# A change to a kernel

A Trainium2 kernel in Tile for eight cores. Each change is traced through the code before it is run; then its result is given, and at the end why.

## The inputs

From the reference program:

~~~python
D_MODEL = 1024
BATCH = 1
SEQ = 1024
DEPTH = 2
N_MIXERS = 2
N_RET_LAYERS = (DEPTH + N_MIXERS - 1) // N_MIXERS
N_NA_LAYERS = DEPTH // N_MIXERS
MIX_WIDTH = D_MODEL
MEM_LEN = 256
MEM_HEADS = 4
MEM_WIDTH = D_MODEL // 4
MEM_HEAD_DIM = MEM_WIDTH // MEM_HEADS
TOK_WIDTH = MIX_WIDTH - MEM_WIDTH
RET_HEADS = 6
RET_HEAD_DIM = TOK_WIDTH // RET_HEADS
RET_CHUNK = 128
RET_ROPE_BASE = 10000.0
GN_EPS = 1e-5
NA_HEADS = 12
NA_HEAD_DIM = TOK_WIDTH // NA_HEADS
GRID_W = 64
NA_WIN_R = 8
NA_WIN_C = 16
NA_QB = 16
NA_KB = 32
FFN_HIDDEN = ((8 * D_MODEL + 3 * 256 - 1) // (3 * 256)) * 256
EPS = 1e-6
kernel_name = "hybrid_retention_natten_memory_encoder"
_drawn_inputs = setup_float32
def setup_float32(seed: int = 0) -> dict:
    key = jax.random.key(0)
    ks = jax.random.split(key, 16)
    f32 = jnp.float32
    x = jax.random.normal(ks[0], (BATCH, SEQ, D_MODEL), f32)
    mem = jax.random.normal(ks[1], (BATCH, MEM_LEN, D_MODEL), f32)
    norm_g = 1.0 + 0.02 * jax.random.normal(ks[2], (DEPTH, 4, D_MODEL), f32)
    mem_norm_g = 1.0 + 0.02 * jax.random.normal(ks[3], (D_MODEL,), f32)
    mem_w_kv = jax.random.normal(ks[4], (D_MODEL, 2 * MEM_WIDTH), f32) * D_MODEL ** -0.5
    ret_w_in = jax.random.normal(ks[5], (N_RET_LAYERS, D_MODEL, 4 * TOK_WIDTH + MEM_WIDTH), f32) * D_MODEL ** -0.5
    ret_w_out = jax.random.normal(ks[6], (N_RET_LAYERS, MIX_WIDTH, D_MODEL), f32) * MIX_WIDTH ** -0.5
    ret_gn_g = 1.0 + 0.02 * jax.random.normal(ks[7], (N_RET_LAYERS, TOK_WIDTH), f32)
    ret_gn_b = 0.02 * jax.random.normal(ks[8], (N_RET_LAYERS, TOK_WIDTH), f32)
    base = jnp.log(-jnp.log(1.0 - 2.0 ** (-5.0 - jnp.arange(RET_HEADS, dtype=f32))))
    ret_decay = base[None, None, :] + 0.05 * jax.random.normal(ks[9], (N_RET_LAYERS, 2, RET_HEADS), f32)
    na_w_in = jax.random.normal(ks[10], (N_NA_LAYERS, D_MODEL, 3 * TOK_WIDTH + MEM_WIDTH), f32) * D_MODEL ** -0.5
    na_w_out = jax.random.normal(ks[11], (N_NA_LAYERS, MIX_WIDTH, D_MODEL), f32) * MIX_WIDTH ** -0.5
    na_rpb = 0.1 * jax.random.normal(ks[12], (N_NA_LAYERS, NA_HEADS, 2 * NA_WIN_R - 1, 2 * NA_WIN_C - 1), f32)
    ffn_w_in = jax.random.normal(ks[13], (DEPTH, D_MODEL, 2 * FFN_HIDDEN), f32) * D_MODEL ** -0.5
    ffn_w_out = jax.random.normal(ks[14], (DEPTH, FFN_HIDDEN, D_MODEL), f32) * FFN_HIDDEN ** -0.5
    return {"x": x, "mem": mem, "norm_g": norm_g, "mem_norm_g": mem_norm_g, "mem_w_kv": mem_w_kv,
            "ret_w_in": ret_w_in, "ret_w_out": ret_w_out, "ret_gn_g": ret_gn_g, "ret_gn_b": ret_gn_b,
            "ret_decay": ret_decay, "na_w_in": na_w_in, "na_w_out": na_w_out, "na_rpb": na_rpb,
            "ffn_w_in": ffn_w_in, "ffn_w_out": ffn_w_out}
def setup_float32(seed=0):
    import zlib
    import numpy as np
    out = dict(_drawn_inputs(seed))
    spreads = {}
    factors = {'mem_norm_g': 8.0, 'ret_gn_g': 12.435, 'ret_gn_b': 26.221, 'na_rpb': 25.409}
    for name, (base, spread) in spreads.items():
        noise = np.random.default_rng([zlib.crc32(name.encode()), seed]).standard_normal(out[name].shape)
        drawn = base * np.exp(spread * noise) if base else spread * noise
        out[name] = __import__('jax').numpy.asarray(drawn.astype(out[name].dtype))
    for name, factor in factors.items():
        out[name] = (out[name] * factor).astype(out[name].dtype)
    return out
def setup_inputs():
    return {k: jnp.asarray(v).astype(jnp.bfloat16) for k, v in setup_float32(0).items()}
~~~

## The kernel

This version passes the check below. Parts that the changes do not touch are left out, as marked.

~~~python
import numpy as np
import ml_dtypes
import concourse.bass as bass
from concourse import mybir
from concourse.libnrt import get_dma_mask_from_physical, logical_to_physical_core_id, PhysicalAddress
from concourse.kernels.custom_comms.operand import DstId, remote_transfer
from contextlib import ExitStack
ACT = mybir.ActivationFunctionType
ALU = mybir.AluOpType
AX = mybir.AxisListType
BF = mybir.dt.bfloat16
F32 = mybir.dt.float32
NEG = -1e30
GROUPS = [list(range(8))]
NCH = 11
# ... lines 16 to 21 stand in the diff
    p = np.arange(128)
    pb = np.zeros((8, 128, 1536))
    pf = np.zeros((8, 128, 304))
    BIG = 3e38
    for r in range(8):
        P, s = r // 2, r % 2
        loc = [128 * s + p, 128 * (1 - s) + p]
        for t in range(2):
            ang = (256 * P + loc[t])[:, None] * inv[None, :]
            c, sn = np.cos(ang), np.sin(ang)
            pb[r, :, t * 128:(t + 1) * 128] = np.concatenate([c, c], 1)
            pb[r, :, 256 + t * 128:256 + (t + 1) * 128] = np.concatenate([-sn, sn], 1)
        qpos = np.concatenate(loc)
        for u in range(2):
            rel = qpos[None, :] - loc[u][:, None]
            pb[r, :, 512 + u * 256:512 + (u + 1) * 256] = np.where(rel >= 0, rel, BIG)
            pb[r, :, 1024 + u * 256:1024 + (u + 1) * 256] = np.where(rel <= 0, -rel, BIG)
        for t in range(2):
            for h in range(3):
                pf[r, :, t * 6 + h] = 255 - loc[t]
                pf[r, :, t * 6 + 3 + h] = loc[t]
        T = 256 * P + qpos
        for k in range(3):
            j = k if k < P else k + 1
            for h in range(3):
                row = k * 3 + h
                if j < P:
                    pf[r, row, 12:268] = T - (256 * j + 255)
                    pf[r, row, 268 + h] = 1
# ... lines 51 to 64 stand in the diff
                        pf[r, 32 * par + 15, col] = NEG
                    pf[r, 32 * par + 16, col] = NEG
    ident = np.eye(128)
    rbase = np.zeros((128, 6, 2, 128))
    for par in range(2):
        for v in range(2):
            o = 64 * v + 32 * par
            rbase[32 * par + 15, :, v, o:o + 31] = 1.0
            rbase[32 * par + 16, :, v, o + 31] = 1.0
    shared = np.concatenate([ident, rbase.reshape(128, 1536)], axis=1)
    band = np.zeros((64, 64, 2, 64))
    for kc in range(64):
# ... lines 77 to 87 left out
def kernel(tc, ins, outs):
# ... lines 89 to 95 left out
    V, S, G, P = nc.vector, nc.scalar, nc.gpsimd, nc.tensor
    pid = nc.partition_id()
    sd = pid % 2
    with ExitStack() as es:
        const = es.enter_context(tc.tile_pool(name="const", bufs=1))
        wpool = es.enter_context(tc.tile_pool(name="wpool", bufs=1))
        ffw = es.enter_context(tc.tile_pool(name="ffw", bufs=3))
        act = es.enter_context(tc.tile_pool(name="act", bufs=1))
        work = es.enter_context(tc.tile_pool(name="work", bufs=2))
        small = es.enter_context(tc.tile_pool(name="small", bufs=4))
        psa = es.enter_context(tc.tile_pool(name="psa", bufs=4, space=bass.MemoryType.PSUM))
        psx = {}
        def open_ps(name, bufs):
            if psx:
                psx["cm"].__exit__(None, None, None)
            psx["cm"] = tc.tile_pool(name=name, bufs=bufs, space=bass.MemoryType.PSUM)
            psx["pool"] = psx["cm"].__enter__()
        open_ps("psb", 4)
        def bank(name="bk"):
            return psa.tile([128, 512], F32, name=name, tag="a")
        def bank2(name="bk2"):
            return psx["pool"].tile([128, 512], F32, name=name, tag="b")
        def trp(name="tr", pool=None):
# ... lines 119 to 134 stand in the diff
            for arm in tc.SwitchCoreId([mybir.EngineType.Pool], n=128):
                lg = arm.logical
                r = lg % 8
                def phys(q):
                    return logical_to_physical_core_id(lg - r + q, arm.pa.node_id, trn_type="TRN2")
                for (q, src, dst) in plan(r):
                    pa = PhysicalAddress.from_phys(phys(q))
                    cc.remote_dma_fused([remote_transfer(
                        dst_ids=[DstId(rid=pa.rid, pnc=pa.pnc)],
                        dma_engine_mask=get_dma_mask_from_physical(phys(r), phys(q)),
                        remote_sem=sem.sem, src=src, dst=dst)])
                inc = sum(bin(get_dma_mask_from_physical(phys(q), phys(r))).count("1")
                          for q in range(8) for (d, _, _) in plan(q) if d == r)
                cc.wait_inc(sem, inc, acquire=acquire)
        def swap(src, dst, sem):
            send(lambda r: [(r ^ 1, src, dst)], src, sem, [dst])
        dma = nc.sync.dma_start
        xb = work.tile([128, 1024], BF, name="xb", tag="xc")
# ... lines 153 to 155 left out
        ident = sh[:]
        w0 = ins["ret_w_in"][0].rearrange("(k p) n -> p k n", p=128)
        w1 = ins["na_w_in"][0].rearrange("(k p) n -> p k n", p=128)
        def load_row(src, name, tag):
            t = work.tile([128, 1024], BF, name=name, tag=tag)
            dma(out=t[:], in_=src.partition_broadcast(128))
            return t
        def load_gr(l, i):
            return load_row(ins["norm_g"][l, i], "gr", "gr")
        def load_pg(i):
            return load_row(ins["norm_g"][i // 2, 1 + 2 * (i % 2)], "pg", "pg")
        def load_w(w, nm, base, n=384):
            t = wpool.tile([128, 8, n], BF, name="w" + nm, tag="w" + nm)
# ... lines 169 to 175 stand in the diff
        dma(out=pf[:], in_=pf_d[bass.ds(pid * 128, 128), :])
# ... lines 177 to 182 stand in the diff
        dma(out=memt[:], in_=ins["mem"][0].rearrange("(t p) d -> p t d", p=128))
        gr_mem = load_row(ins["mem_norm_g"][:], "gr", "gr")
        wkv = wpool.tile([128, 8, 2, 128], BF, name="wkv")
        for i in range(2):
            dma(out=wkv[:, :, i, :], in_=ins["mem_w_kv"].rearrange("(k p) n -> p k n", p=128)[:, :, colsl(256 * i, 128)])
        wm, _ = load_w(w0, "m", 3072, 128)
        gng = const.tile([128, 384], BF, name="gng")
        gnb = const.tile([128, 384], BF, name="gnb")
        dma(out=gng[:], in_=ins["ret_gn_g"][0, colsl(0, 384)].partition_broadcast(128))
        dma(out=gnb[:], in_=ins["ret_gn_b"][0, colsl(0, 384)].partition_broadcast(128))
        rpd = work.tile([64, 6, 2, 128], BF, name="rpd", tag="f4k")
        dma(out=rpd[:].rearrange("p h v x -> p (h v x)"), in_=sh_d[0:64, 128:1664])
# ... lines 195 to 198 left out
        band = ffw.tile([128, 32, 128], BF, name="band", tag="wi")
# ... lines 200 to 207 left out
        grs[0, 2] = load_gr(0, 2)
        def load_win(l, g0, g1):
            win = ins["ffn_w_in"][l].rearrange("(k p) n -> p k n", p=128)
            gs, ds = [], []
            for gi in range(2 * g0, min(2 * g1, NCH), 2):
                n = min(2, NCH - gi) * 128
                t = ffw.tile([128, 8, 2, 256], BF, name="wi", tag="wi")
                for gu in range(2):
                    ds.append(dma(out=t[:, :, gu, 0:n], in_=win[:, :, bass.ds(sd * 1408 + gu * 2816 + gi * 128, n)]))
                gs.append(t)
            return gs, ds
        def load_wf(l):
            wf = wpool.tile([128, NCH, 1024], BF, name="wf", tag="wf")
            src = ins["ffn_w_out"][l][bass.ds(sd * 1408, 1408), :].rearrange("(c p) n -> p c n", p=128)
            return wf, [dma(out=wf[:, a:b, :], in_=src[:, a:b, :]) for a, b in ((0, 4), (4, 8), (8, 11))]
        neghalf = const.tile([128, 1], F32, name="neghalf")
        V.memset(neghalf[:], -0.5)
        warm = const.tile([128, 1], F32, name="warm")
        S.activation(warm[:], neghalf[:], ACT.Exp)
        def rstd(ss2, eps):
            v = small.tile([128, 1], F32, name="v", tag="rs_v")
            r = small.tile([128, 1], F32, name="r", tag="rs_r")
# ... lines 230 to 256 stand in the diff
        lg = const.tile([128, 6], F32, name="lg")
        S.activation(lg[:], dec[:].rearrange("p d h -> p (d h)"), ACT.Exp)
        V.tensor_scalar(lg[:], lg[:], -1.0, None, op0=ALU.mult)
        kdec = const.tile([128, 2, 6], F32, name="kdec")
# ... lines 261 to 268 stand in the diff
                evac(t, b[:, 0:384])
        def proj_T(aT, w, nch, evac):
            for c in range(nch):
                b = bank("pT")
                for k in range(8):
                    P.matmul(b[:, 0:256], lhsT=w[:, k, c * 128:(c + 1) * 128], rhs=aT[:, :, k, :], start=(k == 0), stop=(k == 7))
                evac(c, b[:, 0:256])
        def rope_evac(o):
            def evac(t, ps):
                raw = work.tile([128, 3, 128], BF, name="raw", tag="xa", bufs=3)
                S.copy(raw[:].rearrange("p h d -> p (h d)"), ps)
                a = work.tile([128, 3, 128], BF, name="ra", tag="xb", bufs=3)
                b = work.tile([128, 3, 128], BF, name="rb", tag="xb", bufs=3)
                C = pb[:, t * 128:(t + 1) * 128].unsqueeze(1).to_broadcast([128, 3, 128])
                V.tensor_tensor(a[:], raw[:], C, op=ALU.mult)
                for (x, y) in ((0, 64), (64, 0)):
                    sn = pb[:, 256 + t * 128 + x:256 + t * 128 + x + 64].unsqueeze(1).to_broadcast([128, 3, 64])
                    V.tensor_tensor(b[:, :, x:x + 64], raw[:, :, y:y + 64], sn, op=ALU.mult)
                V.tensor_tensor(o[:, t], a[:], b[:], op=ALU.add)
            return evac
        def heads_T(src, name):
            o = act.tile([128, 3, 256], BF, name=name)
            for u in range(2):
                t = trp()
                for hh in range(3):
                    P.transpose(t[:, hh * 128:(hh + 1) * 128], src[:, u, hh, :], ident)
# ... lines 295 to 308 stand in the diff
            for hh in range(h0, h0 + n):
                for t in range(2):
                    P.matmul(b[:, (hh - h0) * 256:(hh - h0 + 1) * 256], lhsT=kr[:, t, hh, :], rhs=vfb[:, t, hh::3, :], start=(t == 0), stop=(t == 1))
            st_done = (V.tensor_copy if h0 else S.copy)(st[:, :, h0:h0 + n, :].rearrange("p d h e -> p h d e"), b[:, 0:n * 256].rearrange("p (h d e) -> p h d e", h=n, d=2))
        def state_plan(r):
            res = []
            for q in range(r % 2, 8, 2):
                if q != r:
                    slot = r // 2 if r < q else r // 2 - 1
                    res.append((q, st[:, 0 if q > r else 1].rearrange("p h e -> p (h e)"), rx[:, slot, :]))
            return res
        send(state_plan, None, cc.sems[1], [rx[:]])
        qr = work.tile([128, 2, 3, 128], BF, name="qr", tag="xc")
        proj_tok(aT, wq, rope_evac(qr))
        qT = heads_T(qr, "qT")
        kT = heads_T(kr, "kT")
        dmask = const.tile([128, 2, 3, 256], BF, name="dmask")
        for hh in range(3):
            t1 = work.tile([128, 2, 256], BF, name="t1", tag="f2k", bufs=3)
            t2 = work.tile([128, 2, 256], BF, name="t2", tag="f2k", bufs=3)
            S.activation(t1[:].rearrange("p a b -> p (a b)"), pb[:, 512:1024], ACT.Exp, scale=lg[:, hh:hh + 1])
            S.activation(t2[:].rearrange("p a b -> p (a b)"), pb[:, 1024:1536], ACT.Exp, scale=lg[:, 3 + hh:4 + hh])
            G.tensor_tensor(dmask[:, :, hh, :], t1[:], t2[:], op=ALU.add)
        lgs = small.tile([128, 6], F32, name="lgs")
        lsel = small.tile([128, 1], F32, name="lsel")
        V.tensor_tensor(lgs[:], lg[:], pf[:, 268:274], op=ALU.mult)
        V.tensor_reduce(lsel[:], lgs[:], axis=AX.X, op=ALU.add)
        c9 = const.tile([9, 256], BF, name="c9")
        S.activation(c9[:], pf[0:9, 12:268], ACT.Exp, scale=lsel[0:9, :])
        qj = act.tile([128, 3, 3, 256], BF, name="qj", tag="A")
        for j in range(3):
            for h0, n in ((0, 2), (2, 1)):
                b = bank2("cjp")
# ... lines 342 to 348 stand in the diff
            for i, (u, hh) in enumerate(items):
                P.matmul(b[:, i * 256:(i + 1) * 256], lhsT=kT[:, hh, u * 128:(u + 1) * 128], rhs=qT[:, hh, :], start=True, stop=True)
            V.scalar_tensor_tensor(osl(sT), b[:].rearrange("p (i t) -> p i t", i=2), SCALE, osl(dmask), op0=ALU.mult, op1=ALU.mult)
        scores(((0, 0), (0, 1)), lambda x: x[:, 0, 0:2, :])
        scores(((1, 0), (1, 1)), lambda x: x[:, 1, 0:2, :])
        scores(((0, 2), (1, 2)), lambda x: x[:, :, 2, :])
        g1 = act.tile([128, 2, 384], BF, name="g1")
        g2 = act.tile([128, 2, 384], BF, name="g2")
        def g_evac(t, ps):
            gt = work.tile([128, 384], F32, name="gt", tag="f2k", bufs=3)
# ... lines 359 to 370 stand in the diff
        for k in range(8):
            P.matmul(b[:, 0:256], lhsT=wkv[:, k, 0, :], rhs=mT[:, :, k, :], start=(k == 0), stop=(k == 7))
        S.copy(mk[:], b[:, 0:256])
        b = bank("mvp")
        for t in range(2):
            for k in range(8):
                P.matmul(b[:, t * 128:(t + 1) * 128], lhsT=mT[:, t, k, :], rhs=wkv[:, k, 1, :], start=(k == 0), stop=(k == 7))
        S.copy(mv[:].rearrange("p t d -> p (t d)"), b[:, 0:256])
        def mem_attention(aT, wm, dst, tpool=None):
            mq = act.tile([128, 2, 256], BF, name="mq", tag="mq")
            G.memset(mq[:], 0.0)
            def evac(c, ps):
# ... lines 383 to 385 left out
            for t in range(2):
# ... lines 387 to 389 left out
                mx = small.tile([128, 2], F32, name="mx", tag="mx")
                V.tensor_reduce(mx[:], sc[:].rearrange("p (h m) -> p h m", h=2), axis=AX.X, op=ALU.max, negate=True)
                p = work.tile([128, 2, 256], BF, name="mp", tag="xa", bufs=3)
                sm = small.tile([128, 2], F32, name="sm", tag="sm")
# ... lines 394 to 397 left out
                t_ = trp(pool=psa)
# ... lines 399 to 402 left out
                pT = work.tile([128, 512], BF, name="mpT", tag="xb", bufs=3)
# ... lines 404 to 412 left out
        for t in (1, 0):
            yp = bank2("yp")
            for hh in range(3):
# ... lines 416 to 418 left out
                for j in range(3):
                    P.matmul(yp[:, o:o + 128], lhsT=qj[:, j, hh, t * 128:(t + 1) * 128], rhs=rx[:, j, hh * 128:(hh + 1) * 128], start=False, stop=(j == 2))
            st3 = small.tile([128, 3, 6], F32, name="st3", tag="st3")
            mv3 = small.tile([128, 3, 2], F32, name="mv3", tag="mv3")
            for i in range(3):
                V.bn_stats(st3[:, i, :], yp[:, i * 128:(i + 1) * 128])
                V.bn_aggr(mv3[:, i, :], st3[:, i, :])
            ve = small.tile([128, 3], F32, name="ve", tag="ve")
            rs3 = small.tile([128, 3], F32, name="rs3", tag="rs3")
            V.tensor_scalar(ve[:], mv3[:, :, 1], 1e-5, None, op0=ALU.add)
            G.tensor_tensor(rs3[:], ve[:], neghalf[:].to_broadcast([128, 3]), op=ALU.pow)
            for i in range(3):
# ... lines 431 to 474 stand in the diff
                t_ = trp(pool=psa)
                for c in range(4):
                    P.transpose(t_[:, c * 128:(c + 1) * 128], o[:, t, c * 128:(c + 1) * 128], ident)
                (S.copy if t else V.tensor_copy)(mix[:, t].rearrange("p c t -> p (c t)"), t_[:, 0:512])
            for t in (1, 0):
                ps = [bank("wo%d" % c) for c in range(2)]
                for c in range(2):
                    for k in range(4):
# ... lines 483 to 493 stand in the diff
                w = gs[gi // 2]
                bs = []
                for gu in range(2):
                    b = bank("gu%d" % gu)
                    bs.append(b)
                    if gi == 0:
                        for t in range(2):
                            for c in range(n):
                                o = c * 256 + t * 128
                                for k in range(8):
                                    P.matmul(b[:, o:o + 128], lhsT=w[:, k, gu, c * 128:(c + 1) * 128], rhs=aT[:, t, k, :], start=(k == 0), stop=(k == 7))
                    else:
                        for c in range(n):
                            for k in range(8):
                                P.matmul(b[:, c * 256:(c + 1) * 256], lhsT=w[:, k, gu, c * 128:(c + 1) * 128], rhs=aT[:, :, k, :], start=(k == 0), stop=(k == 7))
                m = n * 256
                th = work.tile([128, 512], F32, name="th", tag="f2k", bufs=3)
                S.activation(th[:, 0:m], bs[0][:, 0:m], ACT.Tanh, scale=0.5)
                u = work.tile([128, 512], F32, name="u", tag="f2k", bufs=3)
                V.scalar_tensor_tensor(u[:, 0:m], th[:, 0:m], 1.0, bs[0][:, 0:m], op0=ALU.add, op1=ALU.mult)
                V.tensor_tensor(hT[:, gi:gi + n, :].rearrange("p c t -> p (c t)"), u[:, 0:m], bs[1][:, 0:m], op=ALU.mult)
            for t in (1, 0):
                ps = [bank("fo%d" % c) for c in range(2)]
# ... lines 517 to 525 stand in the diff
        gs += load_win(0, 2, 6)[0]
        pgs.append(load_pg(1))
        mix_out(yn, wo, 0)
        wk, _ = load_w(w1, "k", 768)
        wv, _ = load_w(w1, "v", 1536)
        wq, _ = load_w(w1, "q", 0)
        wm, _ = load_w(w1, "m", 2304, 128)
# ... lines 533 to 566 stand in the diff
        G.memset(qz[:], 0.0)
        def q_evac(c, ps):
            for o in range(2):
                S.activation(qz[64 * o:64 * o + 64, 2 * c + o, :], ps[64 * o:64 * o + 64, :], ACT.Copy, scale=0.125)
# ... lines 571 to 606 stand in the diff
            V.memset(f[:], 0.0)
        def fslot(r):
            return fins[r // 3][:, r % 3, :]
        with tc.collective(replica_groups=GROUPS, shared_outs=[f[:] for f in fins], sems=7) as c2:
            for arm in tc.SwitchCoreId([mybir.EngineType.Pool], n=128):
                lg = arm.logical
                r = lg % 8
                def phys(q):
                    return logical_to_physical_core_id(lg - r + q, arm.pa.node_id, trn_type="TRN2")
                if r:
                    pa = PhysicalAddress.from_phys(phys(0))
                    c2.remote_dma_fused([remote_transfer(
                        dst_ids=[DstId(rid=pa.rid, pnc=pa.pnc)],
                        dma_engine_mask=get_dma_mask_from_physical(phys(r), phys(0)),
                        remote_sem=c2.sems[r - 1].sem, src=hb[:], dst=fslot(r))])
                else:
                    c2.wait_entry_barrier(synchronizes=[f[:] for f in fins])
                    for q in range(1, 8):
                        m = get_dma_mask_from_physical(phys(q), phys(0))
                        c2.wait_inc(c2.sems[q - 1], bin(m).count("1"), acquire=[fslot(q)])
# ... lines 627 to 631 left out
~~~

## The check

Each version is built for the chip and then run in the instruction-level simulator with its race detector on. The run must end, and the outputs must be finite and agree with the reference within bounds. A version can fail by a data race, a semaphore race, a deadlock, NaN or inf, wrong values, a read of memory that it has not written, or a refusal by the build. The simulator fills memory that was never written with NaN and refuses most reads of bytes that still belong to an earlier tile. Tile gives a tile its slot at its first write; tiles of one tag take their slots in the order in which the code first writes them, while other ready work may be reordered; a deadlock over slots is found when the kernel is built. The race detector takes semaphore waits and drains, with what follows from them, as order. Queue order serves between TensorE's matmuls and transposes, except in the row-tile case below; on another engine it does not order a compute instruction's write after an earlier compute instruction's read, whatever the distance. It also counts as data races, when nothing orders them, two engines on one PSUM bank and 32-partition quadrant, reads included; two matmuls from different row tiles of one tiling mode into one bank and quadrant; and two Pool instructions in which different Q7 cores both read or both write the same 16 partitions, the cores being counted from each operand's start partition. A wait on an engine's compute instruction covers its earlier compute instructions. Most reads of SBUF or PSUM bytes last written under another tensor's name are refused, padding included.

## Change 1, to the kernel above

~~~diff
--- before.py
+++ after.py
@@ -16,6 +16,15 @@
 SCALE = 128 ** -0.5
 def input_shard_spec():
     return {"x": (None, ("core_a", "core_b", "hbm"), None)}
+def _kv_slots(q):
+    P, s = q // 2, q % 2
+    if P == 0:
+        return {(1, 0): 2, (1, 1): 3}
+    if P == 3:
+        return {(2, 0): 2, (2, 1): 3}
+    if s == 0:
+        return {(P - 1, 0): 5, (P - 1, 1): 2, (P + 1, 0): 3, (P + 1, 1): 4}
+    return {(P - 1, 0): 2, (P - 1, 1): 4, (P + 1, 0): 5, (P + 1, 1): 3}
 def _tables():
     half = 64
     inv = 10000.0 ** (-np.arange(half) / half)
@@ -51,14 +60,17 @@
                 else:
                     pf[r, row, 12:268] = 256 * j - T
                     pf[r, row, 268 + 3 + h] = 1
+        chunk = {0: 2 * P + s, 1: 2 * P + 1 - s}
+        for (pp, j), slot in _kv_slots(r).items():
+            chunk[slot] = 2 * pp + (s if j == 0 else 1 - s)
         for t in range(2):
-            for e in range(12):
-                b, hf, par2 = e // 4, (s if (e % 4) // 2 == 0 else 1 - s), e % 2
-                kr = 4 * (P - 1 + b) + 2 * hf + par2
+            for e in range(10):
+                slot = e // 2 if e < 8 else (5 if t == 0 else 4)
+                kr = 2 * chunk[slot] + e % 2 if slot in chunk else -1
                 for par in range(2):
                     qr = 4 * P + 2 * (s if t == 0 else 1 - s) + par
                     rs = min(max(qr - 4, 0), 8)
-                    col = 274 + t * 12 + e
+                    col = 274 + t * 10 + e
                     if rs <= kr < rs + 8:
                         pf[r, 32 * par + kr - qr + 7, col] = 1.0
                     else:
@@ -119,16 +131,22 @@
             return (pool or psx["pool"]).tile([128, 1024], BF, name=name, tag="a" if pool else "b")
         def gate(dma, after):
             tc.add_manual_dep(dma.ins, after.ins.name, mybir.DependencyInfo(mybir.DependencyClass.Sync, mybir.DependencyReason.DATA), reason="order of the loads")
+        zeros = const.tile([128, 512], BF, name="zeros")
+        V.memset(zeros[:], 0.0)
+        def keep_warm(n, after=None):
+            b = bank2("warm") if "sp" not in psx else psx["pool"].tile([128, 1024], F32, name="warm", tag="sp")
+            for _ in range(n):
+                m = P.matmul(b[:, 0:512], lhsT=zeros[:, 0:128], rhs=zeros[:], start=True, stop=True)
+                if after is not None:
+                    tc.add_manual_dep(m.ins, after.ins.name, mybir.DependencyInfo(mybir.DependencyClass.Sync, mybir.DependencyReason.DATA), reason="pace")
         def colsl(base, n):
             return bass.ds(sd * n + base, n)
         aTs = [act.tile([128, 2, 8, 128], BF, name="aT%d" % i) for i in range(2)] * 2
         rcv = [act.tile([128, 1024], BF, name="rcv%d" % i) for i in range(2)] * 2
         rx = act.tile([128, 3, 384], BF, name="rx")
-        kvp = act.tile([128, 1536], BF, name="kvp")
-        kvn = act.tile([128, 1536], BF, name="kvn")
-        V.memset(kvp[:], 0.0)
-        V.memset(kvn[:], 0.0)
-        shared_outs = [t[:] for t in aTs[:2] + rcv[:2] + [rx, kvp, kvn]]
+        kv = act.tile([128, 6, 768], BF, name="kv")
+        G.memset(kv[:, 2:6, :], 0.0)
+        shared_outs = [t[:] for t in aTs[:2] + rcv[:2] + [rx, kv]]
         cm = tc.collective(replica_groups=GROUPS, shared_outs=shared_outs, sems=12)
         cc = cm.__enter__()
         def send(plan, src, sem, acquire):
@@ -169,7 +187,6 @@
             return t, dma(out=t[:], in_=w[:, :, colsl(base, n)])
         grs = {(0, 0): load_gr(0, 0)}
         wk, _ = load_w(w0, "k", 768)
-        wv, _ = load_w(w0, "v", 1536)
         pb = const.tile([128, 1536], BF, name="pb")
         dma(out=pb[:], in_=pb_d[bass.ds(pid * 128, 128), :])
         pf = const.tile([128, 304], F32, name="pf")
@@ -177,6 +194,7 @@
         dec = const.tile([128, 2, 3], BF, name="dec")
         for d in range(2):
             dma(out=dec[:, d, :], in_=ins["ret_decay"][0, d, colsl(0, 3)].partition_broadcast(128))
+        wv, _ = load_w(w0, "v", 1536)
         wq, wq_d = load_w(w0, "q", 0)
         wg, _ = load_w(w0, "g", 2304)
         memt = work.tile([128, 2, 1024], BF, name="memt", tag="f4k")
@@ -230,27 +248,37 @@
             V.tensor_scalar(v[:], ss2[:, 0:1], ss2[:, 1:2], eps, op0=ALU.add, op1=ALU.add)
             G.tensor_tensor(r[:], v[:], neghalf[:], op=ALU.pow)
             return r
-        def sumsq(src):
+        def sumsq(src, on_act=False):
             ss2 = small.tile([128, 2], F32, name="ss2", tag="ss2")
             junk = work.tile([128, 512], BF, name="junk", tag="junk", bufs=1)
             S.activation(junk[:], src[:, 0:512], ACT.Square, scale=1.0 / 32, accum_out=ss2[:, 0:1])
-            junk2 = work.tile([128, 512], BF, name="junk2", tag="junk2", bufs=1)
-            V.tensor_tensor_reduce(junk2[:], src[:, 512:1024], src[:, 512:1024], 1.0 / 1024, 0.0, op0=ALU.mult, op1=ALU.add, accum_out=ss2[:, 1:2])
+            if on_act:
+                junk = work.tile([128, 512], BF, name="junk", tag="junk", bufs=1)
+                S.activation(junk[:], src[:, 512:1024], ACT.Square, scale=1.0 / 32, accum_out=ss2[:, 1:2])
+            else:
+                junk2 = work.tile([128, 512], BF, name="junk2", tag="junk2", bufs=1)
+                V.tensor_tensor_reduce(junk2[:], src[:, 512:1024], src[:, 512:1024], 1.0 / 1024, 0.0, op0=ALU.mult, op1=ALU.add, accum_out=ss2[:, 1:2])
             return ss2
-        def norm_T(src, gr, dst, pool=None):
-            r = rstd(sumsq(src), 1e-6)
+        def to_T(src, r, gr, dst, pool, eng=None, evacs=None):
             xn = work.tile([128, 1024], BF, name="xn", tag="xn", bufs=1)
             for c in range(2):
                 sl = slice(c * 512, (c + 1) * 512)
-                V.scalar_tensor_tensor(xn[:, sl], src[:, sl], r[:], gr[:, sl], op0=ALU.mult, op1=ALU.mult)
+                if eng is None:
+                    V.scalar_tensor_tensor(xn[:, sl], src[:, sl], r[:], gr[:, sl], op0=ALU.mult, op1=ALU.mult)
+                else:
+                    eng.scalar_tensor_tensor(xn[:, sl], src[:, sl], r[:], gr[:, sl], op0=ALU.mult, op1=ALU.mult)
                 t = trp("nt%d" % c, pool)
                 for k in range(4):
                     P.transpose(t[:, k * 128:(k + 1) * 128], xn[:, c * 512 + k * 128:c * 512 + (k + 1) * 128], ident)
-                last = (V.tensor_copy if c else S.copy)(dst[:, c * 4:c * 4 + 4, :].rearrange("p k t -> p (k t)"), t[:, 0:512])
+                last = (evacs or (S.copy, V.tensor_copy))[c](dst[:, c * 4:c * 4 + 4, :].rearrange("p k t -> p (k t)"), t[:, 0:512])
             return last
         h = act.tile([128, 1024], F32, name="h")
         aT = aTs[0]
-        done = norm_T(xb[:], grs[0, 0], aT[:, 0])
+        keep_warm(16)
+        ss2 = sumsq(xb[:])
+        msq = const.tile([128, 1], F32, name="msq")
+        V.tensor_tensor(msq[:], ss2[:, 0:1], ss2[:, 1:2], op=ALU.add)
+        done = to_T(xb[:], rstd(ss2, 1e-6), grs[0, 0], aT[:, 0], None)
         gate(wq_d, done)
         swap(aT[:, 0], aT[:, 1], cc.sems[0])
         G.tensor_copy(h[:], xb[:])
@@ -261,8 +289,8 @@
         V.tensor_tensor(kdec[:], pf[:, 0:12].rearrange("p (t x) -> p t x", t=2), lg[:].unsqueeze(1).to_broadcast([128, 2, 6]), op=ALU.mult)
         S.activation(kdec[:], kdec[:], ACT.Exp)
         V.tensor_scalar(kdec[:], kdec[:], SCALE, None, op0=ALU.mult)
-        def proj_tok(aT, w, evac):
-            for t in range(2):
+        def proj_tok(aT, w, evac, tiles=(0, 1)):
+            for t in tiles:
                 b = bank("pj")
                 for k in range(8):
                     P.matmul(b[:, 0:384], lhsT=aT[:, t, k, :], rhs=w[:, k, :], start=(k == 0), stop=(k == 7))
@@ -295,14 +323,15 @@
                 V.tensor_copy(o[:, :, u * 128:(u + 1) * 128], t[:, 0:384].rearrange("p (h t) -> p h t", h=3))
             return o
         kr = act.tile([128, 2, 3, 128], BF, name="kr")
-        proj_tok(aT, wk, rope_evac(kr))
         vb = act.tile([128, 2, 3, 128], BF, name="vb")
         vfb = act.tile([128, 2, 6, 128], BF, name="vfb", tag="B")
         def v_evac(t, ps):
             S.copy(vb[:, t].rearrange("p h d -> p (h d)"), ps)
             for d in range(2):
-                V.tensor_tensor(vfb[:, t, 3 * d:3 * d + 3, :], vb[:, t], kdec[:, t, 3 * d:3 * d + 3].unsqueeze(2).to_broadcast([128, 3, 128]), op=ALU.mult)
-        proj_tok(aT, wv, v_evac)
+                (G if d else V).tensor_tensor(vfb[:, t, 3 * d:3 * d + 3, :], vb[:, t], kdec[:, t, 3 * d:3 * d + 3].unsqueeze(2).to_broadcast([128, 3, 128]), op=ALU.mult)
+        for t in range(2):
+            proj_tok(aT, wk, rope_evac(kr), (t,))
+            proj_tok(aT, wv, v_evac, (t,))
         st = act.tile([128, 2, 3, 128], BF, name="st")
         for h0, n in ((0, 2), (2, 1)):
             b = bank2("kvp")
@@ -342,7 +371,9 @@
                 for hh in range(n):
                     r = j * 3 + h0 + hh
                     P.matmul(b[:, hh * 256:(hh + 1) * 256], lhsT=ident[0:9, r:r + 1].to_broadcast([9, 128]), rhs=c9[:], start=True, stop=True)
-                V.tensor_tensor(qj[:, j, h0:h0 + n, :], b[:, 0:n * 256].rearrange("p (h t) -> p h t", h=n), qT[:, h0:h0 + n, :], op=ALU.mult)
+                S.copy(qj[:, j, h0:h0 + n, :].rearrange("p h t -> p (h t)"), b[:, 0:n * 256])
+        for j in range(3):
+            V.tensor_tensor(qj[:, j], qj[:, j], qT[:], op=ALU.mult)
         sT = act.tile([128, 2, 3, 256], BF, name="sT", tag="C")
         def scores(items, osl):
             b = bank2("sps")
@@ -359,12 +390,28 @@
             S.activation(gt[:], ps, ACT.Tanh, scale=0.5)
             gs = work.tile([128, 384], BF, name="gs", tag="xb", bufs=3)
             V.scalar_tensor_tensor(gs[:], gt[:], 1.0, ps, op0=ALU.add, op1=ALU.mult)
-            V.scalar_tensor_tensor(g1[:, t], gs[:], 0.5, gng[:], op0=ALU.mult, op1=ALU.mult)
-            V.scalar_tensor_tensor(g2[:, t], gs[:], 0.5, gnb[:], op0=ALU.mult, op1=ALU.mult)
+            G.scalar_tensor_tensor(g1[:, t], gs[:], 0.5, gng[:], op0=ALU.mult, op1=ALU.mult)
+            G.scalar_tensor_tensor(g2[:, t], gs[:], 0.5, gnb[:], op0=ALU.mult, op1=ALU.mult)
         proj_tok(aT, wg, g_evac)
+        rsel = const.tile([128, 2, 6, 20], BF, name="rsel")
+        oneh = const.tile([64, 20], BF, name="oneh")
+        gate(G.tensor_copy(oneh[:], pf[0:64, 274:294]), st_done)
+        b = bank("rselp")
+        for hh in range(6):
+            for v in range(2):
+                P.matmul(b[:, v * 120 + hh * 20:v * 120 + (hh + 1) * 20], lhsT=rpd[:, hh, v, :], rhs=oneh[:], start=True, stop=True)
+        S.copy(rsel[:].rearrange("p v h e -> p (v h e)"), b[:, 0:240])
+        bias = act.tile([128, 6, 20, 64], BF, name="bias")
+        bflat = bias[:].rearrange("p h e k -> p (h e) k")
+        for kg in range(0, 64, 4):
+            b = bank2("bps")
+            for u in range(4):
+                kc = kg + u
+                P.matmul(b[:, u * 120:(u + 1) * 120], lhsT=band[:, kc % 32, :], rhs=rsel[:, kc // 32].rearrange("p h e -> p (h e)"), start=True, stop=True)
+            S.copy(bflat[:, :, kg:kg + 4], b[:, 0:480].rearrange("p (k n) -> p n k", k=4))
         mT = work.tile([128, 2, 8, 128], BF, name="mT", tag="f4k")
         for t in range(2):
-            norm_T(memt[:, t, :], gr_mem, mT[:, t])
+            to_T(memt[:, t, :], rstd(sumsq(memt[:, t, :], True), 1e-6), gr_mem, mT[:, t], None, G, (S.copy, S.copy))
         mk = act.tile([128, 256], BF, name="mk")
         mv = act.tile([128, 2, 128], BF, name="mv")
         b = bank("mkp")
@@ -431,44 +478,52 @@
                 V.tensor_scalar(yn[:, t, i * 128:(i + 1) * 128], yp[:, i * 128:(i + 1) * 128], mv3[:, i, 0:1], rs3[:, i:i + 1], op0=ALU.subtract, op1=ALU.mult)
             V.tensor_tensor(yn[:, t, 0:384], yn[:, t, 0:384], g1[:, t], op=ALU.mult)
             V.tensor_tensor(yn[:, t, 0:384], yn[:, t, 0:384], g2[:, t], op=ALU.add)
-        rsel = const.tile([128, 2, 6, 24], BF, name="rsel")
-        oneh = const.tile([64, 24], BF, name="oneh")
-        V.tensor_copy(oneh[:], pf[0:64, 274:298])
-        b = bank("rselp")
-        for hh in range(6):
-            for v in range(2):
-                P.matmul(b[:, v * 144 + hh * 24:v * 144 + (hh + 1) * 24], lhsT=rpd[:, hh, v, :], rhs=oneh[:], start=True, stop=True)
-        V.tensor_copy(rsel[:].rearrange("p v h e -> p (v h e)"), b[:, 0:288])
-        bias = act.tile([128, 6, 24, 64], BF, name="bias")
-        bflat = bias[:].rearrange("p h e k -> p (h e) k")
-        for i, kg in enumerate(range(0, 64, 3)):
-            b = bank("bps")
-            m = min(3, 64 - kg)
-            for u in range(m):
-                kc = kg + u
-                P.matmul(b[:, u * 144:(u + 1) * 144], lhsT=band[:, kc % 32, :], rhs=rsel[:, kc // 32].rearrange("p h e -> p (h e)"), start=True, stop=True)
-            (V.tensor_copy if i % 2 else S.copy)(bflat[:, :, kg:kg + m], b[:, 0:m * 144].rearrange("p (k n) -> p n k", k=m))
         def give(pss, i):
             sb = work.tile([128, 1024], BF, name="sb", tag="sb", bufs=1)
             S.copy(sb[:, 0:512], pss[0][:])
             V.tensor_copy(sb[:, 512:1024], pss[1][:])
             swap(sb[:], rcv[i][:], cc.sems[2 + i])
-        def take(ps, i, eps, bf_out=None):
+        def add_partner(ps, i, c):
+            P.matmul(ps[c][:], lhsT=ident, rhs=rcv[i][:, c * 512:(c + 1) * 512], start=False, stop=True)
+        def take(ps, i, eps, gr=None, dst=None, bf_out=None):
             pg = pgs[i]
             ss2 = small.tile([128, 2], F32, name="ss2", tag="ss2")
+            cz = small.tile([128, 2], F32, name="cz", tag="cz")
+            bz = small.tile([128, 2], F32, name="bz", tag="bz")
             zg = work.tile([128, 1024], F32, name="zg", tag="f4k")
-            for c in range(2):
-                P.matmul(ps[c][:], lhsT=ident, rhs=rcv[i][:, c * 512:(c + 1) * 512], start=False, stop=True)
+            sls = [slice(0, 512), slice(512, 1024)]
+            def ztimesh(c):
+                junk = work.tile([128, 512], BF, name="junk", tag="junk", bufs=1)
+                S.activation(junk[:], zg[:, sls[c]], ACT.Square, scale=1.0 / 32, accum_out=cz[:, c:c + 1])
+                junk2 = work.tile([128, 512], BF, name="junk2", tag="junk2", bufs=1)
+                V.tensor_tensor_reduce(junk2[:], zg[:, sls[c]], h[:, sls[c]], 2.0 / 1024, 0.0 if c == 0 else bz[:, 0:1], op0=ALU.mult, op1=ALU.add, accum_out=bz[:, c:c + 1])
             for c in range(2):
                 junk = work.tile([128, 512], BF, name="junk", tag="junk", bufs=1)
                 S.activation(junk[:], ps[c][:], ACT.Square, scale=1.0 / 32, accum_out=ss2[:, c:c + 1])
-                d = 1 - c
-                V.tensor_tensor(zg[:, d * 512:(d + 1) * 512], ps[d][:], pg[:, d * 512:(d + 1) * 512], op=ALU.mult)
+                z = V.tensor_tensor(zg[:, sls[c]], ps[c][:], pg[:, sls[c]], op=ALU.mult)
+                if c == 0 and bf_out is None:
+                    ztimesh(0)
+            keep_warm(4)
             r = rstd(ss2, eps)
-            dst = h if bf_out is None else bf_out
+            if bf_out is not None:
+                for c in range(2):
+                    V.scalar_tensor_tensor(bf_out[:, sls[c]], zg[:, sls[c]], r[:], h[:, sls[c]], op0=ALU.mult, op1=ALU.add)
+                return
+            keep_warm(3, z)
+            ztimesh(1)
+            u = small.tile([128, 1], F32, name="u1", tag="u1")
+            V.tensor_scalar(u[:], cz[:, 0:1], cz[:, 1:2], r[:], op0=ALU.add, op1=ALU.mult)
+            V.tensor_scalar(u[:], u[:], bz[:, 1:2], r[:], op0=ALU.add, op1=ALU.mult)
+            V.tensor_scalar(msq[:], u[:], msq[:], None, op0=ALU.add)
+            v2 = small.tile([128, 1], F32, name="v2", tag="rs_v")
+            V.tensor_scalar(v2[:], msq[:], 1e-6, None, op0=ALU.add)
+            r2 = small.tile([128, 1], F32, name="r2", tag="rs_r")
+            G.tensor_tensor(r2[:], v2[:], neghalf[:], op=ALU.pow)
             for c in range(2):
-                sl = slice(c * 512, (c + 1) * 512)
-                V.scalar_tensor_tensor(dst[:, sl], zg[:, sl], r[:], h[:, sl], op0=ALU.mult, op1=ALU.add)
+                hw = V.scalar_tensor_tensor(h[:, sls[c]], zg[:, sls[c]], r[:], h[:, sls[c]], op0=ALU.mult, op1=ALU.add)
+                if c == 0:
+                    keep_warm(4, hw)
+            to_T(h[:], r2, gr, dst, psa)
         def mix_out(o, wo, i):
             mix = work.tile([128, 2, 4, 128], BF, name="mix", tag="mix", bufs=1)
             for t in (1, 0):
@@ -483,11 +538,12 @@
                         P.matmul(ps[c][:], lhsT=mix[:, t, k, :], rhs=wo[:, k, c * 512:(c + 1) * 512], start=(k == 0), stop=(t == 1 and k == 3))
                 if t:
                     give(ps, i)
-            take(ps, i, 1e-6)
-        def ffn(l, gs, wf, bf_out=None):
+            for c in range(2):
+                add_partner(ps, i, c)
+            take(ps, i, 1e-6, grs[i // 2, 2], aTs[i + 1][:, 0])
+            swap(aTs[i + 1][:, 0], aTs[i + 1][:, 1], cc.sems[6 + i])
+        def ffn(l, gs, wf, **kw):
             aT = aTs[2 * l + 1]
-            norm_T(h[:], grs[l, 2], aT[:, 0], psa)
-            swap(aT[:, 0], aT[:, 1], cc.sems[6 + 2 * l])
             hT = act.tile([128, NCH, 256], BF, name="hT", tag="A")
             for gi in range(0, NCH, 2):
                 n = min(2, NCH - gi)
@@ -517,9 +573,12 @@
                 for c in range(2):
                     for k in range(NCH):
                         P.matmul(ps[c][:], lhsT=hT[:, k, t * 128:(t + 1) * 128], rhs=wf[:, k, c * 512:(c + 1) * 512], start=(k == 0), stop=(t == 1 and k == NCH - 1))
+                        if c == 1 and k == 6 and t == 0:
+                            add_partner(ps, 2 * l + 1, 0)
                 if t:
                     give(ps, 2 * l + 1)
-            take(ps, 2 * l + 1, 4e-6, bf_out)
+            add_partner(ps, 2 * l + 1, 1)
+            take(ps, 2 * l + 1, 4e-6, **kw)
         gs, ds = load_win(0, 0, 2)
         gate(ds[0], st_done)
         wf, _ = load_wf(0)
@@ -533,34 +592,27 @@
         wo = load_wout(ins["na_w_out"][0])
         grs[1, 0] = load_gr(1, 0)
         pgs.append(load_pg(2))
-        gs1, _ = load_win(1, 0, 2)
-        ffn(0, gs, wf)
+        ffn(0, gs, wf, gr=grs[1, 0], dst=aTs[2][:, 0])
+        aT = aTs[2]
+        swap(aT[:, 0], aT[:, 1], cc.sems[7])
         open_ps("psc", 2)
-        aT = aTs[2]
-        norm_T(h[:], grs[1, 0], aT[:, 0], psa)
-        swap(aT[:, 0], aT[:, 1], cc.sems[7])
-        kvo = act.tile([128, 1536], BF, name="kvo", tag="B")
+        psx["sp"] = True
         def k_evac(c, ps):
-            (V.tensor_copy if c == 1 else S.copy)(kvo[:, c * 256:(c + 1) * 256], ps)
+            (V.tensor_copy if c == 1 else S.copy)(kv[:, 0:2, c * 128:(c + 1) * 128], ps.rearrange("p (t x) -> p t x", t=2))
+        dones = []
+        def v1_evac(t, ps):
+            dones.append((V.tensor_copy if t else S.copy)(kv[:, t, 384:768], ps))
+        proj_tok(aT, wv, v1_evac, (0,))
         proj_T(aT, wk, 3, k_evac)
-        def v1_evac(t, ps):
-            r = (V.tensor_copy if t else S.copy)(kvo[:, 768 + t * 384:768 + (t + 1) * 384], ps)
-            dones.append(r)
-        dones = []
-        proj_tok(aT, wv, v1_evac)
+        proj_tok(aT, wv, v1_evac, (1,))
         def kv_plan(r):
-            res = []
-            if r + 2 < 8:
-                res.append((r + 2, kvo[:], kvp[:]))
-            if r - 2 >= 0:
-                res.append((r - 2, kvo[:], kvn[:]))
-            return res
-        send(kv_plan, None, cc.sems[9], [kvp[:], kvn[:]])
-        m1, ds = load_win(1, 2, 3)
+            return [(q, kv[:, j, :], kv[:, slot, :]) for q in range(r % 2, 8, 2)
+                    for (pp, j), slot in _kv_slots(q).items() if pp == r // 2]
+        send(kv_plan, None, cc.sems[9], [kv[:, 2:6, :]])
+        gs1, ds = load_win(1, 0, 3)
         gate(ds[0], dones[1])
         wf1, _ = load_wf(1)
-        m2, _ = load_win(1, 3, 6)
-        gs1 = gs1 + m1 + m2
+        gs1 += load_win(1, 3, 6)[0]
         pgs.append(load_pg(3))
         grs[1, 2] = load_gr(1, 2)
         qz = act.tile([128, 6, 256], BF, name="qz", tag="C")
@@ -571,36 +623,38 @@
         proj_T(aT, wq, 3, q_evac)
         O = act.tile([128, 2, 512], BF, name="O", tag="O")
         mem_attention(aT, wm, O[:, :, 384:512])
-        blocks = (kvp, kvo, kvn)
         for t in (1, 0):
             for hh in range(6):
                 pr = hh // 2
+                last = 5 if t == 0 else 4
                 sp = psx["pool"].tile([128, 1024], F32, name="sp", tag="sp")
-                bs = bias[:, hh, t * 12:(t + 1) * 12, :].rearrange("p e k -> p (e k)")
-                for bi in (1, 0, 2):
-                    o = bi * 256
-                    P.matmul(sp[:, o:o + 256], lhsT=ident, rhs=bs[:, o:o + 256], start=True, stop=False)
-                    P.matmul(sp[:, o:o + 256], lhsT=qz[:, hh, t * 128:(t + 1) * 128], rhs=blocks[bi][:, pr * 256:(pr + 1) * 256], start=False, stop=True)
+                bs = bias[:, hh, t * 10:(t + 1) * 10, :].rearrange("p e k -> p (e k)")
+                q_ = qz[:, hh, t * 128:(t + 1) * 128]
+                P.matmul(sp[:, 0:512], lhsT=ident, rhs=bs[:, 0:512], start=True, stop=False)
+                P.matmul(sp[:, 0:512], lhsT=q_, rhs=kv[:, 0:4, pr * 128:(pr + 1) * 128], start=False, stop=True)
+                P.matmul(sp[:, 512:640], lhsT=ident, rhs=bs[:, 512:640], start=True, stop=False)
+                P.matmul(sp[:, 512:640], lhsT=q_, rhs=kv[:, last, pr * 128:(pr + 1) * 128], start=False, stop=True)
                 mx = small.tile([128, 1], F32, name="nmx", tag="nmx")
-                V.tensor_reduce(mx[:], sp[:, 0:768], axis=AX.X, op=ALU.max, negate=True)
-                p = work.tile([128, 768], BF, name="np", tag="xa", bufs=3)
+                V.tensor_reduce(mx[:], sp[:, 0:640], axis=AX.X, op=ALU.max, negate=True)
+                p = work.tile([128, 640], BF, name="np", tag="xa", bufs=3)
                 sm = small.tile([128, 1], F32, name="nsm", tag="nsm")
-                S.activation(p[:], sp[:, 0:768], ACT.Exp, bias=mx[:], accum_out=sm[:])
+                S.activation(p[:], sp[:, 0:640], ACT.Exp, bias=mx[:], accum_out=sm[:])
                 ri = small.tile([128, 1], F32, name="nri", tag="nri")
                 V.reciprocal(ri[:], sm[:])
                 t_ = trp(pool=psa)
-                for e in range(6):
+                for e in range(5):
                     P.transpose(t_[:, e * 128:(e + 1) * 128], p[:, e * 128:(e + 1) * 128], ident)
-                pT = work.tile([128, 768], BF, name="npT", tag="xb", bufs=3)
-                V.tensor_copy(pT[:], t_[:, 0:768])
+                pT = work.tile([128, 640], BF, name="npT", tag="xb", bufs=3)
+                V.tensor_copy(pT[:], t_[:, 0:640])
                 ov = bank("ov")
-                for e in range(6):
-                    v0 = 768 + (e % 2) * 384 + hh * 64
-                    P.matmul(ov[:, 0:64], lhsT=pT[:, e * 128:(e + 1) * 128], rhs=blocks[e // 2][:, v0:v0 + 64], start=(e == 0), stop=(e == 5))
+                for e in range(5):
+                    slot = e if e < 4 else last
+                    v0 = 384 + hh * 64
+                    P.matmul(ov[:, 0:64], lhsT=pT[:, e * 128:(e + 1) * 128], rhs=kv[:, slot, v0:v0 + 64], start=(e == 0), stop=(e == 4))
                 S.activation(O[:, t, hh * 64:(hh + 1) * 64], ov[:, 0:64], ACT.Copy, scale=ri[:])
         mix_out(O, wo, 2)
         hb = work.tile([128, 1024], BF, name="hb", tag="xc")
-        ffn(1, gs1, wf1, hb)
+        ffn(1, gs1, wf1, bf_out=hb)
         cm.__exit__(None, None, None)
         fins = [wpool.tile([128, 3, 1024], BF, name="fin%d" % i, tag="w" + nm) for i, nm in enumerate("kvq")]
         for f in fins:
~~~

### Trace

1. Hunks in order.
 - `_kv_slots`: new map from (pair, half) to a slot 2..5.
 - `_tables`: `pf` columns 274.. go from 24 to 20.
 - `zeros`, `keep_warm`: PE matmuls into psb tag `b`, or psc tag `sp`.
 - `kv` [128,6,768] replaces `kvp`, `kvn`, `kvo`; the memset moves to Pool.
 - The `wv` load moves.
 - `sumsq(on_act)`, `to_T`, `msq` replace `norm_T`.
 - `proj_tok` gains `tiles`; K and V interleave; half of `vfb` goes to Pool.
 - `qj` is copied, then multiplied in place.
 - `g1`, `g2` go to Pool; `rsel` and `bias` are built earlier with 20 columns per head.
 - Memory norm runs on ACT and Pool.
 - `take` predicts the next mean square and writes the next `aT`; `add_partner` is split out; swaps on sems 6, 8 move into `mix_out`.
 - Layer 1 K/V exchange uses sem 9; the `load_win` loads are regrouped; attention uses 640 keys.

2. Slots. A chunk is 128 tokens, two grid rows. Core 0 (P=0): rows 0..3 have rs=0, so they need rows 0..7, chunks 0..3. Slots 0,1 are its own and 2,3 are pair 1. Core 2 (P=1, s=0): t=0 is chunk 2, rows 4,5, needing rows 0..8, chunks 0..4; t=1 is chunk 3, rows 6,7, needing rows 2..10, chunks 1..5. The map gives slot 5 = chunk 0, slot 2 = chunk 1, slot 3 = chunk 4, slot 4 = chunk 5. Slots 0..3 plus 5 are {2,3,1,4,0}; plus 4 are {2,3,1,4,5}. Both are exact.

3. Odd parity, core 5 (P=2, s=1): t=0 is chunk 5, needing 3..7; t=1 is chunk 4, needing 2..6. Slot 2 = (1,0) = chunk 3, slot 4 = (1,1) = chunk 2, slot 5 = (3,0) = chunk 7, slot 3 = (3,1) = chunk 6. Exact again. Core 7: rs=8, chunks 4..7, all in slots 0..3. An absent slot has `kr = -1`, below any rs, so its column takes NEG in row 15.

4. Exchange counts. `kv_plan(0)`: only q=2 has pp=0, two transfers. `kv_plan(2)`: q=0 takes (1,0),(1,1) and q=4 takes (1,0),(1,1), four transfers. Core 0 waits for core 2's two; core 2 waits for two from 0 and two from 4. `inc` sums the same plan over q, and the wait is for the full total, so no intermediate count is trusted. Sem 9 has no other use; sems 0, 1, 2..5, 6, 7, 8 are each used once.

5. Does a remote write meet the local `G.memset(kv[:, 2:6, :], 0.0)`? It precedes `cc.__enter__()`, and `kv` is in `shared_outs`. Independently, a middle core's neighbour can send layer 1 K/V only after the state exchange on sem 1 and several swaps. For edge cores slots 4,5 stay zero and are masked; 0 probability times 0 stays finite. Local evacuations touch only slots 0,1, disjoint from the incoming ones. Source and destination in one tensor is also the form of `swap(aT[:, 0], aT[:, 1], ...)`, with disjoint halves.

6. Layout. `k_evac` writes `kv[:, 0:2, c*128:...]`, [128,2,128], from a [128,256] bank viewed as (t x). V goes to 384:768, token partitions. Score matmuls: N=512 in bank 0 of `sp`, then 128 columns at 512 in bank 1; each group starts and stops within its own bank. Bias columns t*10..t*10+9 follow slots 0,1,2,3,last; the PV loop uses the same order. The reads reach only 640.

7. Bias. 6 heads × 20 = 120; `rselp` uses 240 columns, `bps` 4×120 = 480 ≤ 512. kg runs 0, 4, ..., 60, and kg=28 stays inside `kc // 32 == 0`. `oneh` reads `pf[0:64, 274:294]`, inside 304. `st_done` is assigned earlier in the code.

8. Slots of `f4k` (two): `memt`, `rpd`, then `mT`. Can `mT` wait on something behind it? `rpd` is now last read by the `rselp` matmuls, which depend on `oneh` and `st_done`, not on `mT`. The slot frees and the first `mT` write proceeds. `zg` follows after the `mkp`/`mvp` reads. Closed.

9. `wi` (three slots): `band`, two tiles, four tiles; `band` is freed earlier than before. Layer 1 takes 3+3, total 6 = ceil(11/2). The last three wait for ffn(1), which needs `grs[1, 2]`, loaded later in code. Does that block? `gr` is another tag; its load is ready work that may be placed ahead of loads lacking a slot. No tag order forces a cycle.

10. `take` arithmetic. New h = h + r·zg, so the mean square grows by r²·mean(zg²) + 2r·mean(zg·h). `cz` is the first via scale 1/32. `bz` uses 2/1024 and chains half 0 through `bz[:, 0:1]`. `u = (cz0+cz1)*r`, then `(u + bz1)*r`: exactly the growth. `msq` starts as mean x² of `xb`, which is copied into h. `ztimesh(1)` reads old h before the `hw` writes; Tile orders that write after the read. The pointer start value is a [P,1] fp32 operand; the Trainium skill allows scalar operands as an immediate or a [P,1], and two pointers in one instruction share fp32 in the `u` lines. Whether the builder takes a pointer at that place is not shown.

11. Same-engine hazards. `bz[:, 0:1]` is written by one V instruction and read as a scalar by a later one; the Trainium skill's VectorE page warns that the DRAIN does not make this safe. Tile derives the wait from tile accesses, so it is ordered.

12. PSUM in `take`. ACT squares `ps[c]` while V multiplies the same bank: a collision by the Trainium skill's PSUM page if unordered, reads included. Both access one Tile tensor, and Tile serializes same-bank pairs of two engines. At most one PSUM input per V instruction: `zg` takes `ps` and SBUF `pg`. `to_T` adds two `a` banks to the two of `ps`: four of four.

13. `add_partner(ps, 2l+1, 0)` at t=0, c=1, k=6: the c=0 loop has already issued k=0..10 with stop False, so the addition closes that bank's group. Banks of c=0 and c=1 differ. Both cores have given t=1 before waiting, so there is no mutual wait.

14. `keep_warm`: `zeros` is memset first. The outputs are never read; tiles release after the matmuls. Paced matmuls wait on `z` or `hw`, both V instructions that need nothing later on PE. With `"sp"` set after `open_ps("psc", 2)`, tiles are two banks × 2; psa 4 + 4 = 8 banks.

15. Buffers reused across layers. `rcv[0]` is rewritten by give(2), after the sem 7 swap, whose data depends on the partner's take(1) and hence its read at take(0). a1's right half is rewritten on sem 8 after the sem 4 exchange, which follows the partner's ffn(0). Ordered by data.

16. Pool operands. The new G instructions use only SBUF and start at partition 0, so each Q7 core keeps its own 16 partitions. The Trainium skill does not list `scalar_tensor_tensor` for GpSimd; refusal is a residual possibility. `qj`: `c9` is bf16 and a selecting matmul reproduces it, so the extra rounding loses nothing.

17. Weighing. No step ended in a fault. The riskiest new access is the remote write into `kv[:, 2:6]`, closed by `shared_outs` before entry and `acquire` of `kv[:, 2:6, :]`. What remains is builder acceptance of the Pool `scalar_tensor_tensor` and of the pointer start value. The forecast is a pass.

Verdict before the run: it passes the check (chance of passing: 80 in 100).

### Result

The version was refused by the build.

~~~text
ValueError: I-1216: Engine Pool is invalid for TensorScalarPtr instruction. Must be DVE. A scalar_tensor_tensor runs only on the Vector engine (DVE), and the compiler refuses the program. Use nc.vector.scalar_tensor_tensor
~~~

## Why change 1 failed

Another version passed the same check. Against the failing version:

~~~diff
--- before.py
+++ after.py
@@ -266,7 +266,9 @@
                 if eng is None:
                     V.scalar_tensor_tensor(xn[:, sl], src[:, sl], r[:], gr[:, sl], op0=ALU.mult, op1=ALU.mult)
                 else:
-                    eng.scalar_tensor_tensor(xn[:, sl], src[:, sl], r[:], gr[:, sl], op0=ALU.mult, op1=ALU.mult)
+                    xf = work.tile([128, 512], F32, name="xf", tag="f2k", bufs=3)
+                    S.activation(xf[:], src[:, sl], ACT.Copy, scale=r[:])
+                    eng.tensor_tensor(xn[:, sl], xf[:], gr[:, sl], op=ALU.mult)
                 t = trp("nt%d" % c, pool)
                 for k in range(4):
                     P.transpose(t[:, k * 128:(k + 1) * 128], xn[:, c * 512 + k * 128:c * 512 + (k + 1) * 128], ident)
@@ -390,8 +392,10 @@
             S.activation(gt[:], ps, ACT.Tanh, scale=0.5)
             gs = work.tile([128, 384], BF, name="gs", tag="xb", bufs=3)
             V.scalar_tensor_tensor(gs[:], gt[:], 1.0, ps, op0=ALU.add, op1=ALU.mult)
-            G.scalar_tensor_tensor(g1[:, t], gs[:], 0.5, gng[:], op0=ALU.mult, op1=ALU.mult)
-            G.scalar_tensor_tensor(g2[:, t], gs[:], 0.5, gnb[:], op0=ALU.mult, op1=ALU.mult)
+            G.tensor_tensor(g1[:, t], gs[:], gng[:], op=ALU.mult)
+            G.tensor_tensor(g2[:, t], gs[:], gnb[:], op=ALU.mult)
+        for x in (gng, gnb):
+            S.activation(x[:], x[:], ACT.Copy, scale=0.5)
         proj_tok(aT, wg, g_evac)
         rsel = const.tile([128, 2, 6, 20], BF, name="rsel")
         oneh = const.tile([64, 20], BF, name="oneh")
~~~

The change moves three `scalar_tensor_tensor` instructions to Pool: `G.scalar_tensor_tensor(g1[:, t], gs[:], 0.5, gng[:], ...)`, its `g2` twin, and, through `to_T(memt[:, t, :], ..., G, (S.copy, S.copy))`, the line `eng.scalar_tensor_tensor(xn[:, sl], src[:, sl], r[:], gr[:, sl], ...)`. The message states the deciding rule: a `scalar_tensor_tensor`, which it names TensorScalarPtr, runs only on DVE. It names no line, so which of the three the build met first is open; each breaks the rule by itself.

In the kernel before, these multiplications were all on `V`: `norm_T` used `V.scalar_tensor_tensor`, and so did `g_evac`.

Both hunks of the repair are needed, and they cure the fault. In `to_T`, ACT scales by `r[:]` into `xf`, and Pool does a plain `tensor_tensor` with `gr`. In `g_evac`, Pool does `tensor_tensor` with `gng` and `gnb`, which ACT halves once in place before `proj_tok(aT, wg, g_evac)` runs the evacuations. Thus gs·(0.5·gng) replaces (gs·0.5)·gng; halving a bfloat16 value of ordinary size is exact. Pool `tensor_tensor` already stood in the earlier kernel, for instance `G.tensor_tensor(dmask[:, :, hh, :], ...)`.

On a chip. The build refuses this version, so no program exists and nothing reaches a chip.

The trace in hindsight. Step 16 reached the place and left it: "The Trainium skill does not list `scalar_tensor_tensor` for GpSimd; refusal is a residual possibility." It checked memories and core partitions, but not whether Pool has the instruction. Step 17 then forecast a pass. The printed code gave a hint: every earlier `scalar_tensor_tensor` is on `V`, while visible Pool arithmetic is `tensor_tensor`, `tensor_copy` and `memset`. That is evidence, not proof. The pointer start value doubted in steps 10 and 17 stands unchanged in the passing version.

Step 2's row ranges hold for core 0 and for core 2: row 4 has rs=0 and row 5 has rs=1, which together give rows 0..8. Step 12's "four of four" omits nothing in `take`, since `keep_warm` draws on `psx["pool"]`. Step 16's rounding remark concerns only `c9`; the in-place product `qj` was not the cause either.

To carry over. When an edit moves a `scalar_tensor_tensor` from the Vector engine to Pool, directly or through an engine argument such as `eng`, check that the opcode exists there before checking memories and partitions: the build accepts it only on DVE.
